# A change to a kernel

A Trainium2 kernel in Tile. Each change is traced through the code before it is run; then its result is given, and at the end why.

## The inputs

From the reference program:

~~~python
D_MODEL = 1024
BATCH = 1
SEQ = 512
DEPTH = 1
HEAD_DIM = 64
ROPE_THETA = 500000.0
ROT_DIM = HEAD_DIM // 4
Q_BLOCK = 128
NEG_INF = -1e30
DIFF_HEADS = 4
DIFF_QK_DIM = HEAD_DIM
DIFF_V_DIM = 2 * HEAD_DIM
MLA_HEADS = 8
MLA_Q_RANK = 384
MLA_KV_RANK = 256
MLA_NOPE_DIM = 64
MLA_ROPE_DIM = 32
MLA_V_DIM = 64
DIL_PATTERNS = ((128, 1), (512, 4), (2048, 16))
DIL_GROUPS = len(DIL_PATTERNS)
DIL_HEADS = 4
DIL_QK_DIM = HEAD_DIM
DIL_V_DIM = 2 * HEAD_DIM
BRANCH_A = DIFF_HEADS * DIFF_V_DIM
BRANCH_B = MLA_HEADS * MLA_V_DIM
BRANCH_C = DIL_HEADS * DIL_V_DIM
N_BRANCHES = 3
IN_SIZES = (DIFF_HEADS * 2 * DIFF_QK_DIM, DIFF_HEADS * 2 * DIFF_QK_DIM, DIFF_HEADS * DIFF_V_DIM,
            MLA_Q_RANK, MLA_KV_RANK, MLA_ROPE_DIM,
            DIL_GROUPS * DIL_HEADS * DIL_QK_DIM, DIL_GROUPS * DIL_HEADS * DIL_QK_DIM,
            DIL_GROUPS * DIL_HEADS * DIL_V_DIM,
            N_BRANCHES * D_MODEL)
IN_WIDTH = int(sum(IN_SIZES))
N_EXPERTS = 16
TOP_K = 2
~~~

The reference program's inputs, by name, type and shape:

~~~text
x: float32 [1, 512, 1024]
positions: int32 [1, 512]
ln_in_g: float32 [1024]
ln_in_b: float32 [1024]
w_in: float32 [1, 1024, 8352]
b_gate: float32 [1, 3072]
lam_q1: float32 [1, 64]
lam_k1: float32 [1, 64]
lam_q2: float32 [1, 64]
lam_k2: float32 [1, 64]
diff_norm_g: float32 [1, 128]
mla_q_norm_g: float32 [1, 384]
mla_kv_norm_g: float32 [1, 256]
w_mla_qb: float32 [1, 384, 768]
w_mla_kvb: float32 [1, 256, 1024]
w_branch_a: float32 [1, 512, 1024]
w_branch_b: float32 [1, 512, 1024]
w_branch_c: float32 [1, 512, 1024]
w_out: float32 [1, 1024, 1024]
ln1_g: float32 [1, 1024]
ln1_b: float32 [1, 1024]
router_w: float32 [1024, 16]
router_bias: float32 [16]
w_exp_gate: float32 [1, 16, 1024, 256]
w_exp_up: float32 [1, 16, 1024, 256]
w_exp_down: float32 [1, 16, 256, 1024]
w_sh_gate: float32 [1, 1024, 256]
w_sh_up: float32 [1, 1024, 256]
w_sh_down: float32 [1, 256, 1024]
ln2_g: float32 [1, 1024]
ln2_b: float32 [1, 1024]
~~~

## The kernel

This version passes the check below. Parts that the changes do not touch are left out, as marked.

~~~python
import itertools
import math
from contextlib import ExitStack
import concourse.bass as bass
import concourse.tile as tile
from concourse import mybir
from concourse._compat import with_exitstack
import concourse._compat as _compat
def _warn_once_fixed(msg, *args, **kwargs):
    pass
_compat.warn_once_per_call_stack = _warn_once_fixed
_compat.log.warn_once_per_call_stack = _warn_once_fixed
# ... lines 13 to 19 left out
BF = mybir.dt.bfloat16
I32 = mybir.dt.int32
AF = mybir.ActivationFunctionType
OP = mybir.AluOpType
AX = mybir.AxisListType
PSUM = bass.MemoryType.PSUM
DRAM = bass.MemoryType.DRAM
D = 1024
S = 512
NT = 4
KB = 8
NE = 16
NL = 3
CAP = 128
ALPHA = 2.0 ** 0.25
LAM_INIT = 0.8 - 0.6 * math.exp(-0.0)
WCH = 2048
NEG = -1e30
THETA = 500000.0
# ... lines 39 to 45 stand in the diff
    def __getattr__(self, name):
        return lambda *a, **k: self.ops.append(lambda: getattr(self.engine, name)(*a, **k))
class Body:
    def __init__(self, ctx, tc, a, stop=None, dbg=None, cap=CAP):
        self.ctx, self.tc, self.nc, self.a = ctx, tc, tc.nc, a
        self.stop, self.dbg, self.cap = stop, dbg or {}, cap
        self.alt = 0
# ... lines 53 to 62 left out
    def recip_sqrt_steps(self, pool, v, eps, n):
# ... lines 64 to 67 left out
        nc.vector.tensor_scalar(ve, v, float(eps), None, op0=OP.add)
# ... lines 69 to 76 left out
        nc.vector.scalar_tensor_tensor(y, t, 1.5, y, op0=OP.add, op1=OP.mult)
# ... lines 78 to 84 left out
    def slot_tile(self, kind):
        n = self.wn[kind]
        self.wn[kind] = (n + 1) % sum(b[kind] for _, *b in self.wps)
        for pool, *b in self.wps:
            if n < b[kind]:
                return pool.tile([128, self.wlen], FR if kind in (1, 2) else F32, name=f"w{kind}", bufs=b[kind])
            n -= b[kind]
    def wpools(self, wlen, *pools):
        self.wlen, self.wps, self.wn = wlen, list(pools), [0, 0, 0, 0]
    def wstart(self, src, n, kind=0):
        raw = self.slot_tile(kind)
        self.nc.sync.dma_start(raw[:, :n], src)
        return raw
    def wsplit(self, raw, n, steps=1, eng=None):
        hi, lo = self.slot_tile(1), self.slot_tile(2)
        for i in range(0, n, n // steps):
            cs = slice(i, i + n // steps)
            self.split(hi[:, cs], lo[:, cs], raw[:, cs], eng)
# ... lines 103 to 105 left out
    def split(self, hi, lo, src, eng=None):
        nc = self.nc
        nc.scalar.activation(hi, src, AF.Copy)
        (eng or nc.vector).tensor_sub(lo, src, hi.bitcast(F32))
    def evac(self, out, src):
        self.alt ^= 1
        if self.alt:
            self.nc.scalar.activation(out, src, AF.Copy)
        else:
            self.nc.vector.tensor_copy(out, src)
    def mm_bank(self):
        return self.ps.tile([128, 512], F32, name="mm", bufs=2)
    def tr_bank(self):
        return self.ps.tile([128, 512], F32, name="tr", bufs=2)
    def sc_bank(self):
        return self.ps.tile([128, 512], F32, name="sc", bufs=2)
    def pv_bank(self):
        return self.ps.tile([128, 512], F32, name="pv", bufs=1)
    def consts(self):
        nc, tc, ctx = self.nc, self.tc, self.ctx
        cp = self.cp = ctx.enter_context(tc.tile_pool(name="consts", bufs=1))
# ... lines 127 to 129 left out
        self.ps = ctx.enter_context(tc.tile_pool(name="psum", bufs=1, space=PSUM))
# ... lines 131 to 134 left out
        nc.gpsimd.dma_start(self.inv, self.a["inv_freq"].to_broadcast([128, 24]))
        self.jp = cp.tile([128, 128], I32, name="jp")
        nc.gpsimd.iota(self.jp, pattern=[[1, 128]], base=0, channel_multiplier=-1)
        self.idf = cp.tile([128, 128], F32, name="idf")
        nc.vector.tensor_scalar(self.idf, self.jp, 0.0, None, op0=OP.is_equal)
        self.idr = cp.tile([128, 128], FR, name="idr")
        nc.vector.tensor_scalar(self.idr, self.jp, 0.0, None, op0=OP.is_equal)
    def rope_tables(self):
# ... lines 143 to 152 left out
        v.tensor_tensor(f["ang"], posf[:, :, None].to_broadcast(sh), inv[:, None, :].to_broadcast(sh), op=OP.mult)
        def rnd(out, src, scale):
            v.tensor_scalar(out, src, scale, None, op0=OP.mult)
            v.tensor_scalar(out, out, 12582912.0, None, op0=OP.add)
            v.tensor_scalar(out, out, -12582912.0, None, op0=OP.add)
# ... lines 158 to 177 left out
        v.tensor_scalar(f["t"], f["t"], -1.0, math.pi / 2, op0=OP.mult, op1=OP.add)
# ... lines 179 to 181 left out
    def masks(self):
        nc, cp = self.nc, self.cp
        dm = self.jp
        mk = cp.tile([128, 9, 128], BF, name="mk")
# ... lines 186 to 204 left out
    def vectors(self):
# ... lines 206 to 217 left out
        nc.gpsimd.dma_start(lam, a["lam"].to_broadcast([128, 256]))
# ... lines 219 to 221 left out
        nc.vector.reduce_sum(sm, pr, axis=AX.X)
# ... lines 223 to 225 left out
        nc.vector.tensor_scalar(self.nlam, self.nlam, -LAM_INIT, None, op0=OP.add)
# ... lines 227 to 230 left out
    def ln_norm(self, pool, x, gb):
        nc = self.nc
        st = pool.tile([128, 2, 6], F32, name="ln_st", bufs=2)
        for i in range(2):
            nc.vector.bn_stats(st[:, i, :], x[:, i * 512:(i + 1) * 512])
        mv = pool.tile([128, 2], F32, name="ln_mv", bufs=2)
        nc.vector.bn_aggr(mv, st)
# ... lines 238 to 240 left out
        nc.scalar.activation(x, x, AF.Identity, scale=rs, bias=nm)
        nc.vector.tensor_mul(x, x, gb[:, 0])
        nc.gpsimd.tensor_add(x, x, gb[:, 1])
    def to_T(self, x, c, hi, lo):
        nc = self.nc
        for g in range(2):
            p = self.tr_bank()
            for k in range(4):
                kb = 4 * g + k
                nc.tensor.transpose(p[:, k * 128:(k + 1) * 128], x[:, kb * 128:(kb + 1) * 128], self.idf)
# ... lines 251 to 253 left out
    def ln_in(self):
        nc, tc, a = self.nc, self.tc, self.a
        self.xctx = ExitStack()
        xp = self.xctx.enter_context(tc.tile_pool(name="xnT", bufs=1, side="right", reuse_waits="tile"))
# ... lines 258 to 261 left out
        self.xn_dram = self.dp.tile([NT, 128, D], F32, name="xn_dram")
        with tc.tile_pool(name="ln0", bufs=1) as lp:
            xs = []
            xin = a["x"].rearrange("(i c) d -> c i d", c=NT)
            for c in range(NT):
                xt = lp.tile([128, D], F32, name="x_in", bufs=NT)
                nc.sync.dma_start(xt, xin[c])
                xs.append(xt)
            gb = lp.tile([128, 2, D], F32, name="gb")
            nc.sync.dma_start(gb, a["ln_in"].to_broadcast([128, 2 * D]))
# ... lines 272 to 276 left out
    def proj(self, src, ncols, use):
# ... lines 278 to 280 left out
        for c2 in range(2):
            p = self.mm_bank().rearrange("p (c n) -> p c n", c=2)
# ... lines 283 to 289 left out
    def rope(self, q, nh, off, half, coff):
        g = self.nc.gpsimd
        sh = [128, NT, nh, half]
        cs = self.cos[:, :, None, coff:coff + half].to_broadcast(sh)
        sn = self.sin[:, :, None, coff:coff + half].to_broadcast(sh)
        x1 = q[:, :, :, off:off + half]
        x2 = q[:, :, :, off + half:off + 2 * half]
        t = [self.qp.tile([128, 128], F32, name=f"rt{i}", bufs=1)[:, :NT * nh * half]
             .rearrange("p (c h d) -> p c h d", c=NT, h=nh) for i in range(4)]
        g.tensor_tensor(t[0], x1, cs, op=OP.mult)
        g.tensor_tensor(t[1], x2, sn, op=OP.mult)
        g.tensor_tensor(t[2], x2, cs, op=OP.mult)
        g.tensor_tensor(t[3], x1, sn, op=OP.mult)
        g.tensor_tensor(x1, t[0], t[1], op=OP.subtract)
# ... lines 304 to 395 left out
        for half in range(2):
# ... lines 397 to 430 left out
        nc.scalar.activation(sq, sq, AF.Exp, scale=-0.5)
        nc.vector.scalar_tensor_tensor(o, o, self.dng, sq, op0=OP.mult, op1=OP.mult)
        nc.gpsimd.dma_start(self.out_dram[h], o)
    def latent_proj(self, i):
# ... lines 435 to 441 left out
        def use(c2, p):
            cs = slice(2 * c2, 2 * c2 + 2)
# ... lines 444 to 501 left out
    def attn_b(self, pr, i, prj):
        nc = self.nc
        qf, kf, V = prj
        scale = 96 ** -0.5
# ... lines 506 to 515 left out
        for half in range(2):
# ... lines 517 to 541 left out
    def attn_c(self, h, q, k, Vs):
        nc = self.nc
        pv = self.pv_bank()
        for half in range(2):
# ... lines 546 to 582 left out
            for l in range(2):
                c = 2 * half + l
# ... lines 585 to 592 left out
        else:
            o = self.E()[:, :S]
            nc.scalar.activation(o, pv, AF.Copy)
# ... lines 596 to 617 left out
    def gm_bank(self):
        return self.ps.tile([128, 512], F32, name="gm", bufs=1)
    def gate(self, e, j):
# ... lines 621 to 623 left out
        p = self.gm_bank()
# ... lines 625 to 627 left out
        nc.scalar.activation(t, p, AF.Tanh, scale=0.5, bias=self.hbg[:, n:n + 1])
# ... lines 629 to 638 left out
    def branch_mm(self, p, j, w, outs, ks):
        cs = slice(j % 2 * 128, (j % 2 + 1) * 128)
        w = [t[:, :1024].rearrange("p (k n) -> p k n", k=4) for t in w]
        for k in ks:
            self.mm3(p, w[0][:, k, cs], w[1][:, k, cs], *outs[k], k == 0, k == 3)
    def gated(self, p, t, u=None):
        self.nc.vector.scalar_tensor_tensor(t, t, 1.0, p, op0=OP.add, op1=OP.mult)
        if u is not None:
            self.nc.gpsimd.tensor_add(t, t, u)
    def store_branch(self, e):
        nc = self.nc
        outs = [self.branch_out(e, k) for k in range(4)]
        for j in range(8):
# ... lines 652 to 659 left out
            p = self.gm_bank()
# ... lines 661 to 663 left out
    def last_branch(self):
# ... lines 665 to 667 left out
        banks = [self.mm_bank, self.mm_bank, self.gm_bank, self.mm_bank, self.mm_bank, self.sc_bank, self.sc_bank,
                 self.gm_bank]
        def begin(j):
# ... lines 671 to 676 left out
            else:
                g[j] = [self.ap.tile([128, S], F32, name="gt", bufs=2) for _ in range(2)]
# ... lines 679 to 684 left out
        for j in range(8):
            self.branch_mm(p[j], j, w[j // 2], outs, range(3, 4))
            t, u = g[j]
            nc.vector.scalar_tensor_tensor(t, t, 1.0, p[j], op0=OP.add, op1=OP.mult)
            (nc.vector if j > 5 else nc.gpsimd).tensor_add(t, t, u)
            nc.scalar.activation(self.xh[:, j], t, AF.Copy, scale=0.5)
# ... lines 691 to 694 left out
    def mix(self):
# ... lines 696 to 700 left out
        xp = pool("x1")
        self.x1 = [xp.tile([128, D], F32, name=f"x1{c}") for c in range(NT)]
        self.wp = pool("w2")
        self.wpools(WCH, (self.wp, 3, 4, 4, 1))
        self.yp = pool("ys")
# ... lines 706 to 708 left out
        self.gb1 = pool("gb1", gctx).tile([128, 2, D], F32, name="gb1")
        with tc.manual_schedule():
            raw = [self.wstart(a["w_out"][q], WCH) for q in range(2)]
            for c in range(NT):
                nc.sync.dma_start(self.x1[c], self.xn_dram[c])
            raw += [self.wstart(a["w_out"][q], WCH) for q in range(2, 4)]
            nc.sync.dma_start(self.gb1, a["ln1"].to_broadcast([128, 2 * D]))
        W = {}
        self.st = [self.lnp.tile([128, 4, 6], F32, name=f"st{c}") for c in range(NT)]
        def wout(q):
            W[q] = [t.rearrange("p (k n) -> p k n", k=KB) for t in self.wsplit(raw[q], WCH, 1 if q else 4)]
        def part(q, c):
            p = self.mm_bank()
# ... lines 722 to 725 left out
            xs = self.x1[c][:, q * 256:(q + 1) * 256]
            nc.vector.scalar_tensor_tensor(xs, xs, ALPHA, p[:, :256], op0=OP.mult, op1=OP.add)
            nc.vector.bn_stats(self.st[c][:, q], xs)
        wout(0)
        wout(1)
        for c in range(NT):
            part(0, c)
        wout(2)
        for c in range(NT):
            part(1, c)
        wout(3)
        self.moe_loads()
        self.rest = lambda: self.region(part, gctx, pool)
    def region(self, part, gctx, pool):
        nc, a = self.nc, self.a
        shw, xT, ps, hs, hT, oh, ix = [], {}, {}, {}, {}, {}, {}
        self.xg, self.eraw, self.eW, self.rs1 = {}, {}, {}, {}
        raw = [self.wstart(a["w_sh"][k], WCH, k // 2 * 3) for k in range(3)]
        self.estart(0, range(2))
        self.estart(1, range(1))
        def token(t, n):
            if t == "P":
                part(n // 10, n % 10)
# ... lines 749 to 754 left out
            elif t == "T":
                xT[n] = self.x_T(self.x1[n], self.xp2 if n == 2 else None)
            elif t == "R":
                nc.scalar.dma_start(self.x1_dram[n * 128:(n + 1) * 128], self.x1[n])
                self.ln1_logits(n, *xT[n])
            elif t == "b":
# ... lines 761 to 764 left out
                self.estart(0, range(2, 3))
                self.estart(1, range(1, 3))
                self.estart(2, range(2))
            elif t == "c":
                gctx.close()
                self.ep = pool("ex", side="right")
# ... lines 771 to 774 left out
            elif t in "GMN":
                if t != "N":
                    ps[n] = self.mm_bank()
                self.ffn_in(*xT[n], shw, ps[n], range(*{"G": (0, 8), "M": (0, 4), "N": (4, 8)}[t]))
                if n == 2 and t != "M":
# ... lines 780 to 782 left out
                    self.estart(2, range(2, 3))
# ... lines 784 to 787 left out
            elif t == "D":
                x = self.x1[n]
                def use(half, y):
                    xs = x[:, half * 512:(half + 1) * 512]
                    nc.vector.scalar_tensor_tensor(xs, xs, ALPHA, y, op0=OP.mult, op1=OP.add)
# ... lines 793 to 801 left out
            elif t == "o":
                oh[n] = self.gather_oh(n)
            elif t == "i":
                self.xg[n] = self.gather_rows(self.gather_ix(oh.pop(n)))
            elif t == "m":
                self.moe_consts()
            elif t == "X":
                self.exT = {0: self.x_T(self.xg.pop(0))}
# ... lines 810 to 814 left out
        self.run(ORDER)
    def run(self, order):
        for s in order.split():
            self.token(s[0], int(s[1:] or 0))
    def token(self, t, n):
        self.region_step(t, n)
    def estart(self, e, ks):
        self.eraw.setdefault(e, {}).update({k: self.wstart(self.a["w_exp"][e, k], WCH, k // 2 * 3) for k in ks})
    def esplit(self, e, k, eng=None):
        self.eW.setdefault(e, {})[k] = self.wsplit(self.eraw[e][k], WCH, eng=eng)
    def moe_loads(self):
        nc, a, rp = self.nc, self.a, self.lnp
        self.rw = rp.tile([128, KB, 16], F32, name="rw")
        nc.gpsimd.dma_start(self.rw, a["router_w"])
        self.rb = rp.tile([128, NE], F32, name="rb")
        nc.gpsimd.dma_start(self.rb, a["router_bias"].to_broadcast([128, NE]))
    def moe_consts(self):
        nc, rw, rp = self.nc, self.rw, self.lnp
        self.rhl = rp.tile([128, KB, 32], FR, name="rhl")
        nc.vector.tensor_copy(self.rhl[:, :, 0:16], rw)
        nc.vector.tensor_sub(self.rhl[:, :, 16:32], rw, self.rhl[:, :, 0:16].bitcast(F32))
        self.lg = rp.tile([128, NT, NE], F32, name="lg")
        it = self.xp.tile([128, 256], F32, name="h", bufs=2)[:, :128].bitcast(I32)
        nc.gpsimd.iota(it, pattern=[[1, 128]], base=1, channel_multiplier=0)
        self.itf = rp.tile([128, 128], F32, name="itf")
# ... lines 840 to 845 stand in the diff
        nc.vector.tensor_scalar(self.pw, self.itf[:, :NE], -1.0, NE + 1.0, op0=OP.mult, op1=OP.add)
        self.eb = rp.tile([128, NE], F32, name="eb")
        nc.vector.tensor_scalar(self.eb, self.itf[:, :NE], float(CAP), -float(CAP), op0=OP.mult, op1=OP.add)
        self.tk = rp.tile([128, NT, 2], BF, name="tk")
        pi = rp.tile([128, 1], I32, name="pi")
        nc.gpsimd.iota(pi, pattern=[[0, 1]], base=0, channel_multiplier=1)
        for c in range(NT):
            nc.vector.tensor_copy(self.tk[:, c, 0:1], pi)
            nc.vector.memset(self.tk[:, c, 1:2], 128.0 * c)
        self.x1_dram = self.dp.tile([S, D], F32, name="x1_dram")
        self.ys_dram = self.dp.tile([(NE - NL) * CAP, D], F32, name="ys_dram")
    def ln1_norm(self, c):
        nc, x = self.nc, self.x1[c]
        mv = self.lnp.tile([128, 2], F32, name="ln_mv", bufs=2)
        nc.vector.bn_aggr(mv, self.st[c])
# ... lines 861 to 864 left out
    def ln1_apply(self, c):
        nc, x = self.nc, self.x1[c]
        rs, nm = self.rs1[c]
        for i in range(2):
            cs = slice(i * 512, (i + 1) * 512)
            nc.scalar.activation(x[:, cs], x[:, cs], AF.Identity, scale=rs, bias=nm)
    def ln1_scale(self, c):
        nc, x, gb = self.nc, self.x1[c], self.gb1
        for i in range(2):
            cs = slice(i * 512, (i + 1) * 512)
            nc.vector.tensor_mul(x[:, cs], x[:, cs], gb[:, 0, cs])
            (nc.vector if c == NT - 1 else nc.gpsimd).tensor_add(x[:, cs], x[:, cs], gb[:, 1, cs])
    def ln1_logits(self, c, xh, xl):
        nc = self.nc
        p = self.pv_bank()
# ... lines 880 to 885 left out
    def route(self, tiles):
        nc, v = self.nc, self.nc.vector
        n = len(tiles)
        ts = slice(tiles[0], tiles[0] + n)
        new = self.lnp.tile
        def R(*sh):
            self.cnt = getattr(self, "cnt", 0) + 1
            return new([128, *sh], F32, name=f"r{self.cnt}")
        if tiles[0] == 0:
            for k in ("rs", "o1", "o2", "sel"):
                setattr(self, k, new([128, NT, NE], BF if k == "sel" else F32, name="r_" + k))
        s, o1, o2 = [t[:, ts] for t in (self.rs, self.o1, self.o2)]
        b = R(n, NE)
        nc.scalar.activation(s, self.lg[:, ts], AF.Exp, scale=-1.0)
        v.tensor_scalar(s, s, 1.0, None, op0=OP.add)
        v.reciprocal(s, s)
        v.tensor_add(b, s, self.rb[:, None, :].to_broadcast([128, n, NE]))
        g = b.rearrange("p c (g k) -> p (c g) k", k=4)
        P = R(4 * n, 6)
# ... lines 905 to 907 left out
        gs, pen = R(n, 4), R(n, 4)
        v.reduce_max(gs.rearrange("p c g -> p (c g)"), P, axis=AX.X)
        def first_max(o, src, m, op=OP.is_equal, scale=None):
            sh = list(src.shape)
            w = self.pw[:, None, :sh[2]].to_broadcast(sh)
            mx = R(n)
            if n == 1:
                v.reduce_max(mx, src, axis=AX.X)
                v.scalar_tensor_tensor(o[:, 0], src[:, 0], mx, self.pw[:, :sh[2]], op0=OP.is_equal, op1=OP.mult)
                v.reduce_max(mx, o, axis=AX.X)
                v.tensor_scalar(o[:, 0], o[:, 0], mx, scale, op0=op, op1=OP.mult if scale else OP.bypass)
                return
            v.reduce_max(mx, src, axis=AX.X)
            v.tensor_tensor(o, src, mx[:, :, None].to_broadcast(sh), op=OP.is_equal)
            v.tensor_tensor(o, o, w, op=OP.mult)
            v.reduce_max(mx, o, axis=AX.X)
            v.tensor_tensor(o, o, mx[:, :, None].to_broadcast(sh), op=op)
            if scale:
                v.tensor_scalar(o, o, scale, None, op0=OP.mult)
        first_max(pen, gs, None, OP.not_equal, -1e30)
        v.tensor_tensor(g, g, pen.rearrange("p c g -> p (c g)")[:, :, None].to_broadcast([128, 4 * n, 4]), op=OP.add)
        first_max(o1, b, None)
        v.scalar_tensor_tensor(b, o1, -3e30, b, op0=OP.mult, op1=OP.add)
        first_max(o2, b, None)
        v.tensor_add(self.sel[:, ts], o1, o2)
    def route_ranks(self):
        nc, v, sel = self.nc, self.nc.vector, self.sel
        p = self.pv_bank()
# ... lines 936 to 942 left out
        self.rkm = self.lnp.tile([128, NT, NE], F32, name="r_rkm")
        v.scalar_tensor_tensor(self.rkm.rearrange("p a b -> p (a b)"), p[:, :64], 1.0,
                               sel.rearrange("p a b -> p (a b)"), op0=OP.add, op1=OP.mult)
        self.rk = self.lnp.tile([128, 5, NE], F32, name="r_rk")
        nc.scalar.activation(self.rk.rearrange("p a b -> p (a b)"), p[:, :80], AF.Copy)
    def route_late(self):
# ... lines 949 to 951 left out
        def R(*sh, dt=F32):
            self.cnt += 1
            return self.lnp.tile([128, *sh], dt, name=f"r{self.cnt}")
        ok, se, u = R(NT, NE), R(NT, NE), R(NT, NE)
        v.tensor_scalar(ok, rk, float(self.cap), None, op0=OP.is_lt)
        far = R(NT, NE)
        v.tensor_copy(far, ok)
        v.memset(far[:, :, NE - NL:], 0.0)
        v.tensor_add(se, rk, self.eb[:, None, :].to_broadcast([128, NT, NE]))
        v.tensor_mul(se, se, far)
        w = [R(NT), R(NT)]
        self.slot = []
        for k, o in enumerate((o1, o2)):
            v.tensor_mul(u, o, s)
            v.reduce_sum(w[k], u, axis=AX.X)
            v.tensor_mul(u, o, se)
            f, i = R(NT), R(NT, dt=I32)
            v.reduce_sum(f, u, axis=AX.X)
            v.tensor_copy(i, f)
            self.slot.append(i)
        tot = R(NT)
# ... lines 973 to 975 left out
        self.wlast = R(NL, NT)
        for k, o in enumerate((o1, o2)):
            v.tensor_mul(w[k], w[k], tot)
            l = self.wlast if k == 0 else R(NL, NT)
            lt = l.rearrange("p e c -> p c e")
            v.tensor_mul(lt, o[:, :, NE - NL:], ok[:, :, NE - NL:])
            v.tensor_tensor(lt, lt, w[k][:, :, None].to_broadcast([128, NT, NL]), op=OP.mult)
            if k:
                v.tensor_add(self.wlast, self.wlast, l)
            v.tensor_mul(u, o, far)
            f = R(NT)
# ... lines 987 to 992 stand in the diff
        for k, o in enumerate((o1, o2)):
            v.tensor_mul(u, o, ok)
            v.tensor_tensor(u, u, w[k][:, :, None].to_broadcast([128, NT, NE]), op=OP.mult)
            if k == 0:
                v.tensor_copy(ov, u)
            else:
                v.tensor_add(ov, ov, u)
        self.over_dram = self.dp.tile([NE, 128, NT], F32, name="over_dram")
        g.dma_start(self.over_dram.rearrange("e p c -> p e c"), over)
        m, self.most = R(1), R(1, dt=I32)
        v.reduce_max(m, self.rk[:, 4], axis=AX.X)
        v.tensor_copy(self.most, m)
    def tick(self, n=1):
        for op in self.late[:n]:
# ... lines 1007 to 1013 stand in the diff
    def gather_ix(self, oh):
        p = self.pv_bank()
        for c in range(NT):
            self.nc.tensor.matmul(p[:, :2], oh[:, c], self.tk[:, c], start=(c == 0), stop=(c == NT - 1))
        return p
    def gather_rows(self, p):
        nc = self.nc
        f = self.ep.tile([128, 1], F32, name="ixf", bufs=3)
# ... lines 1022 to 1028 stand in the diff
    def x_T(self, x, pool=None):
        xh, xl = [(pool or self.xp).tile([128, KB, 128], FR, name=n, bufs=1 if pool else 2) for n in ("xgh", "xgl")]
        self.to_T(x, 0, xh, xl)
        return xh, xl
    def ffn_in(self, xh, xl, W, p=None, kbs=range(KB)):
        p = self.mm_bank() if p is None else p
        for kb in kbs:
# ... lines 1036 to 1044 left out
    def ffn_hT(self, h):
        nc = self.nc
        t = self.tr_bank()
        for k in range(2):
            nc.tensor.transpose(t[:, k * 128:(k + 1) * 128], h[:, k * 128:(k + 1) * 128], self.idf)
        hT = self.xp.tile([128, 2, 128], F32, name="hT", bufs=6)
        nc.scalar.activation(hT, t[:, :256].rearrange("p (a b) -> p a b", a=2), AF.Copy)
        return hT
    def ffn_out(self, hT, w, use):
        w = w.rearrange("p (k n) -> p k n", k=2)
        for half in range(2):
            y = self.sc_bank()
            cs = slice(half * 512, (half + 1) * 512)
            for k in range(2):
                self.nc.tensor.matmul(y, hT[:, k], w[:, k, cs], start=k == 0, stop=k == 1)
            use(half, y)
    def ffn(self, xh, xl, W, use):
        self.ffn_out(self.ffn_hT(self.ffn_act(self.ffn_in(xh, xl, W))), W[2], use)
    def ffn_weights(self, src):
        return [self.wload(src[i], WCH) for i in range(2)] + [self.wstart(src[2], WCH, 3)]
    def overflow(self):
        nc, a = self.nc, self.a
        for (c, half), y in self.yt.items():
            nc.vector.tensor_copy(self.x1[c][:, half * 512:(half + 1) * 512], y)
        free = itertools.cycle(self.yt.values())
        self.mm_bank = self.tr_bank = self.sc_bank = lambda: next(free)
        with self.tc.For_i(0, NE, 1) as e:
            g = self.ep.tile([128, NT], F32, name="over_g", bufs=1)
# ... lines 1073 to 1079 stand in the diff
                    xs = self.x1[c][:, half * 512:(half + 1) * 512]
                    nc.vector.scalar_tensor_tensor(xs, y, g[:, c:c + 1], xs, op0=OP.mult, op1=OP.add)
                self.ffn(xh, xl, W, use)
        out = a["out"].rearrange("(i c) d -> c i d", c=NT)
        for c in range(NT):
            x, st = self.x1[c], self.lnp.tile([128, 2, 6], F32, name="ln_st", bufs=2)
            halves = [x[:, h * 512:(h + 1) * 512] for h in range(2)]
            for h in range(2):
                nc.vector.bn_stats(st[:, h], halves[h])
            self.all(self.ln_chain(x, st, halves))
            self.all(self.ln_scale(x, self.gb2, out[c], False))
    def experts(self):
        nc = self.nc
        xg, W, split = self.xg, self.eW, self.esplit
        xT, hT = self.exT, {}
        self.yl, self.ohT, self.wsl, self.yt = {}, {}, {}, {}
        def out(e):
            if e >= NE - NL:
                t = self.slot_tile(1 if e == NE - 1 else 2)
                hi, lo = self.yl[e] = (t[:, :D], t[:, D:])
                w = self.wsl[e]
                def use(half, y):
                    cs = slice(half * 512, (half + 1) * 512)
                    nc.scalar.activation(hi[:, cs], y, AF.Copy, scale=w)
                    nc.vector.scalar_tensor_tensor(lo[:, cs], y, w, hi[:, cs].bitcast(F32), op0=OP.mult,
                                                   op1=OP.subtract)
            else:
                ys = self.yp.tile([128, D], F32, name="ys", bufs=2)
                def use(half, y):
                    nc.scalar.activation(ys[:, half * 512:(half + 1) * 512], y, AF.Copy)
            self.ffn_out(hT.pop(e), self.eraw[e][2], use)
            if e < NE - NL:
                nc.gpsimd.dma_start(self.ys_dram[e * CAP:(e + 1) * CAP], ys)
# ... lines 1113 to 1121 stand in the diff
            if nxt and e:
# ... lines 1123 to 1136 stand in the diff
                self.combine(rows, range(2))
            h = self.ffn_act(p)
            self.tick()
            if nxt is None:
                self.combine(rows, range(2, 3))
            if nxt:
                xT[nxt] = self.x_T(xg.pop(nxt))
            if e:
# ... lines 1145 to 1156 stand in the diff
            self.to_tokens(0, half)
        out(NE - 1)
        self.combine(rows, range(3, NT))
        self.ln2()
    def back(self):
        rows = []
        for c in range(NT):
            ys = self.slot_tile(3 if c == 1 else 0).rearrange("p (k n) -> p k n", k=2)
            for k in range(2):
                self.nc.gpsimd.indirect_dma_start(
                    out=ys[:, k], out_offset=None, in_=self.ys_dram,
                    in_offset=bass.IndirectOffsetOnAxis(ap=self.slot[k][:, c:c + 1], axis=0))
            rows.append(ys)
        return rows
    def combine(self, rows, tiles):
        nc = self.nc
        for c in tiles:
            x = self.x1[c]
            for k in range(2):
                y, w = rows[c][:, k], self.w[k][:, c:c + 1]
                if c == NT - 1:
                    nc.scalar.activation(y, y, AF.Copy, scale=w)
# ... lines 1179 to 1202 stand in the diff
        y = self.yt.get((c, half))
        for e in range(NE - NL, NE - 1) if y is None else ():
            for part in self.yl[e]:
                if y is None:
                    bank = (self.gm_bank, self.pv_bank, self.mm_bank, self.mm_bank, self.sc_bank, self.sc_bank,
                            self.tr_bank, self.tr_bank)[2 * c + half]
                    y = self.yt[c, half] = bank()
                nc.tensor.matmul(y, self.ohT[e][:, ts], part[:, cs], start=e == NE - NL and part is self.yl[e][0],
                                 stop=False)
        if end:
            nc.tensor.matmul(y, self.idf, self.x1[c][:, cs], start=False, stop=False)
            for i, part in enumerate(self.yl[NE - 1]):
                nc.tensor.matmul(y, self.ohT[NE - 1][:, ts], part[:, cs], start=False, stop=i == 1)
        return y
    def ln2(self):
        nc, gb = self.nc, self.gb2
        out = self.a["out"].rearrange("(i c) d -> c i d", c=NT)
        chain, scale = {}, {}
        for c in range(NT + 1):
            small, big = chain.get(c - 1, iter(())), scale.get(c - 2, iter(()))
            if c < NT:
                if c % 2 == 0:
                    xo = self.slot_tile(2).bitcast(F32).rearrange("p (c n) -> p c n", c=2)
                st = self.lnp.tile([128, 2, 6], F32, name="ln_st", bufs=2)
                chain[c] = self.ln_chain(xo[:, c % 2], st, [self.yt.get((c, h)) or self.to_tokens(c, h) for h in range(2)])
                scale[c] = self.ln_scale(xo[:, c % 2], gb, out[c], c == NT - 1)
            for half in range(2):
                if c < NT:
                    y = self.to_tokens(c, half, True)
                    self.step(small, 2)
                    nc.vector.bn_stats(st[:, half, :], y)
                    self.step(big, 1)
                    self.step(small, 2)
                else:
                    self.step(small, 2)
                    self.step(big, 1)
            self.step(small, 99)
            self.step(big, 99)
        self.step(scale[NT - 1], 99)
    def all(self, ops):
        for _ in ops:
            pass
    def step(self, ops, n):
        for _ in range(n):
            next(ops, None)
    def ln_chain(self, o, st, y):
        nc = self.nc
        mv = self.lnp.tile([128, 2], F32, name="ln_mv", bufs=2)
        nc.vector.bn_aggr(mv, st)
        yield
        rs = yield from self.recip_sqrt_steps(self.lnp, mv[:, 1:2], 1e-5, 1)
        nm = self.lnp.tile([128, 1], F32, name="ln_nm", bufs=2)
        nc.vector.scalar_tensor_tensor(nm, mv[:, 0:1], -1.0, rs, op0=OP.mult, op1=OP.mult)
        for i in range(2):
            nc.scalar.activation(o[:, i * 512:(i + 1) * 512], y[i], AF.Identity, scale=rs, bias=nm)
    def ln_scale(self, x, gb, out, last):
        nc = self.nc
        for i in range(2):
            cs = slice(i * 512, (i + 1) * 512)
            nc.vector.tensor_mul(x[:, cs], x[:, cs], gb[:, 0, cs])
            (nc.vector if last else nc.gpsimd).tensor_add(x[:, cs], x[:, cs], gb[:, 1, cs])
            if last:
                nc.sync.dma_start(out[:, cs], x[:, cs])
# ... lines 1266 to 1290 left out
def layout(inp):
    import numpy as np
    i = {k: np.asarray(v) for k, v in inp.items()}
    r = {}
    r["x"] = i["x"].reshape(S, D)
# ... lines 1296 to 1298 left out
    r["ln_in"] = np.stack([i["ln_in_g"], i["ln_in_b"]]).reshape(1, 2 * D)
    w = i["w_in"][0].reshape(KB, 128, -1)
    def blk(*parts):
        b = np.concatenate([w[:, :, o:o + n] for o, n in parts], axis=2)
# ... lines 1303 to 1321 left out
    r["w_mla"] = np.concatenate([qb.transpose(2, 1, 0, 3).reshape(4, 128, 576), kvb], axis=2)
# ... lines 1323 to 1330 left out
    r["ln1"] = np.stack([i["ln1_g"][0], i["ln1_b"][0]]).reshape(1, 2 * D)
    r["ln2"] = np.stack([i["ln2_g"][0], i["ln2_b"][0]]).reshape(1, 2 * D)
    r["router_w"] = i["router_w"].reshape(KB, 128, NE).transpose(1, 0, 2).reshape(128, KB * NE)
    r["router_bias"] = i["router_bias"].reshape(1, NE)
    def gated(g, u, d):
        n = g.shape[0]
        gu = np.concatenate([g, u], axis=2).reshape(n, 2, 4, 128, 512).transpose(0, 1, 3, 2, 4).reshape(n, 2, 128, WCH)
        d = d.reshape(n, 1, 2, 128, D).transpose(0, 1, 3, 2, 4).reshape(n, 1, 128, WCH)
        return np.concatenate([gu, d], axis=1)
    r["w_sh"] = gated(i["w_sh_gate"], i["w_sh_up"], i["w_sh_down"])[0]
    r["w_exp"] = gated(i["w_exp_gate"][0], i["w_exp_up"][0], i["w_exp_down"][0])
    return {k: np.ascontiguousarray(v) for k, v in r.items()}
def kernel(**inputs):
# ... lines 1344 to 1348 left out
    for name, v in layout(inputs).items():
        arrays[f"in_{name}"] = v
        aps[name] = nc.dram_tensor(f"in_{name}", v.shape, mybir.dt.from_np(v.dtype), kind="ExternalInput").ap()
    aps["out"] = nc.dram_tensor("out_0", (S, D), F32, kind="ExternalOutput").ap()
# ... lines 1353 to 1355 left out
    return np.asarray(r.results[0]["out_0"]).reshape(1, S, D)
~~~

## The check

Each version is built for the chip and then run in the instruction-level simulator with its race detector on. The run must end, and the outputs must be finite and agree with the reference within bounds. A version can fail by a data race, a semaphore race, a deadlock, NaN or inf, wrong values, a read of memory that it has not written, or a refusal by the build. The simulator fills memory that was never written with NaN and refuses most reads of bytes that still belong to an earlier tile. Tile gives a tile its slot at its first write; tiles of one tag take their slots in the order in which the code first writes them, while other ready work may be reordered; a deadlock over slots is found when the kernel is built. The race detector takes semaphore waits and drains, with what follows from them, as order. Queue order serves between TensorE's matmuls and transposes, except in the row-tile case below; on another engine it does not order a compute instruction's write after an earlier compute instruction's read, whatever the distance. It also counts as data races, when nothing orders them, two engines on one PSUM bank and 32-partition quadrant, reads included; two matmuls from different row tiles of one tiling mode into one bank and quadrant; and two Pool instructions in which different Q7 cores both read or both write the same 16 partitions, the cores being counted from each operand's start partition. A wait on an engine's compute instruction covers its earlier compute instructions. Most reads of SBUF or PSUM bytes last written under another tensor's name are refused, padding included.

## Change 1, to the kernel above

~~~diff
--- before.py
+++ after.py
@@ -39,7 +39,10 @@
 PLAN = "P0 P1 S0 A0 P2 S2 A1 P3 P4 S3 A2 P5 S5 A3 L0 L1 L2 N T Q0 H0 H1 Q1 H2 H3 Q2 H4 H5 Q3 H6 H7 P6 P7 S6 P8 S7 P9 C0 P10 S9 P11 S10 P12 C1 P13 S12 P14 S13 P15 C2 P16 S15 P17 S16 C3"
 ORDER = ("u0 m u1 P20 P21 P30 a0 A0 P22 g0 P31 a1 A1 P23 g1 P32 T0 a2 A2 P33 b g2 a3 T1 A3 R0 M0 g3 R1 c T2 s0 N0 R2 f0 s1 T3 M1 R3 r N1 M2 f1 "
          "h0 N2 k o0 M3 i0 f2 h1 o1 N3 i1 S10 X f3 h2 S11 h3")
+E0 = 99
 AFTER = {0: "o2 i2", 2: "D0", 4: "D1", 6: "D2", 8: "D3"}
+def AHEAD(e):
+    return [e + 3] if e < E0 else [e + 3, e + 4] if e == E0 else [e + 4]
 class Recorder:
     def __init__(self, engine, ops):
         self.engine, self.ops = engine, ops
@@ -840,6 +843,8 @@
         nc.gpsimd.tensor_copy(self.itf, it)
         self.Lm = rp.tile([128, 128], BF, name="Lm")
         nc.vector.tensor_scalar(self.Lm, self.jp, 0.0, None, op0=OP.is_gt)
+        self.idb = rp.tile([128, 128], BF, name="idb")
+        nc.vector.tensor_scalar(self.idb, self.jp, 0.0, None, op0=OP.is_equal)
         self.on = rp.tile([128, 128], BF, name="on")
         nc.vector.memset(self.on, 1.0)
         self.pw = rp.tile([128, NE], F32, name="pw")
@@ -987,6 +992,12 @@
             v.reduce_sum(f, u, axis=AX.X)
             v.tensor_mul(f, f, w[k])
             self.w.append(f)
+        self.wl3 = R(NL, NT, 3, dt=BF)
+        for i in range(3):
+            part = self.wl3[:, :, :, i]
+            v.tensor_copy(part, self.wlast)
+            if i < 2:
+                v.tensor_sub(self.wlast, self.wlast, part)
         over = R(NE, NT)
         v.tensor_scalar(ok, ok, -1.0, 1.0, op0=OP.mult, op1=OP.add)
         ov = over.rearrange("p e c -> p c e")
@@ -1007,7 +1018,7 @@
             op()
         self.late = self.late[n:]
     def gather_oh(self, e):
-        oh = self.ep.tile([128, NT, 128], BF, name="ohx", bufs=2)
+        oh = self.ep.tile([128, NT, 128], BF, name="ohx", bufs=1)
         self.nc.vector.tensor_tensor(oh, self.itf[:, None, :].to_broadcast([128, NT, 128]),
                                      self.rkm[:, :, e, None].to_broadcast([128, NT, 128]), op=OP.is_equal)
         return oh
@@ -1022,7 +1033,7 @@
         nc.vector.reduce_sum(f, p[:, :2], axis=AX.X)
         ix = self.ep.tile([128, 1], I32, name="ix", bufs=3)
         nc.vector.tensor_copy(ix, f)
-        xg = self.ep.tile([128, D], F32, name="xg", bufs=3)
+        xg = self.ep.tile([128, D], F32, name="xg", bufs=4)
         nc.gpsimd.indirect_dma_start(out=xg, out_offset=None, in_=self.x1_dram,
                                      in_offset=bass.IndirectOffsetOnAxis(ap=ix[:, :1], axis=0))
         return xg
@@ -1073,7 +1084,7 @@
             nc.sync.dma_start(g, self.over_dram[bass.ds(e, 1)].rearrange("e p c -> p (e c)"))
             W = self.ffn_weights([a["w_exp"][bass.ds(e, 1), i].rearrange("e p n -> p (e n)") for i in range(3)])
             for c in range(NT):
-                x = self.ep.tile([128, D], F32, name="xg", bufs=3)
+                x = self.ep.tile([128, D], F32, name="xg", bufs=4)
                 nc.sync.dma_start(x, self.x1_dram[c * 128:(c + 1) * 128])
                 xh, xl = self.x_T(x)
                 def use(half, y):
@@ -1113,9 +1124,10 @@
         self.route_late()
         for e in range(NE):
             nxt = e + 1 if e + 1 < NE else None
-            oh = None
             if e + 3 < NE:
-                self.estart(e + 3, range(3))
+                self.estart(e + 3, range(2))
+            if 3 <= e + 2 < NE:
+                self.estart(e + 2, range(2, 3))
             if e == NE - 2:
                 rows = self.back()
             p = self.ffn_in(*xT.pop(e), W[e])
@@ -1123,14 +1135,13 @@
                 for k in range(2):
                     split(nxt, k)
                     self.tick()
-            if e + 3 < NE:
-                oh = self.gather_oh(e + 3)
-                self.tick()
+            ohs = [(n, self.gather_oh(n)) for n in AHEAD(e) if n < NE]
+            self.tick()
             self.run(AFTER.get(e, ""))
             if e == NE - 2:
                 self.last_T(e, ohw)
             if e in (NE - 3, NE - 2):
-                ohw = self.last_oh(2 * e - NE + 3)
+                ohw = self.gather_oh(2 * e - NE + 3)
             if nxt is None:
                 self.gb2 = self.slot_tile(1).bitcast(F32).rearrange("p (k n) -> p k n", k=2)
                 nc.sync.dma_start(self.gb2, self.a["ln2"].to_broadcast([128, 2 * D]))
@@ -1145,12 +1156,12 @@
                 out(e - 1)
             hT[e] = self.ffn_hT(h)
             self.tick()
-            if oh is not None:
-                xg[e + 3] = self.gather_rows(self.gather_ix(oh))
+            for n, oh in ohs:
+                xg[n] = self.gather_rows(self.gather_ix(oh))
             if e in (NE - 3, NE - 2):
                 self.last_T(2 * e - NE + 3, ohw)
             if e == NE - 3:
-                ohw = self.last_oh(e + 1)
+                ohw = self.gather_oh(e + 1)
             if e == 10:
                 self.tick(99)
         for half in range(2):
@@ -1179,24 +1190,18 @@
                     nc.gpsimd.tensor_add(x, x, y)
                 else:
                     nc.vector.scalar_tensor_tensor(x, y, w, x, op0=OP.mult, op1=OP.add)
-    def last_oh(self, e):
-        oh = self.yp.tile([128, NT, 128], F32, name="ohw", bufs=1)
-        self.nc.vector.tensor_tensor(oh, self.itf[:, None, :].to_broadcast([128, NT, 128]),
-                                     self.rkm[:, :, e, None].to_broadcast([128, NT, 128]), op=OP.is_equal)
-        return oh
     def last_T(self, e, oh):
         nc = self.nc
         p, q = self.pv_bank(), self.gm_bank()
         for c in range(NT):
-            nc.tensor.transpose(p[:, c * 128:(c + 1) * 128], oh[:, c], self.idf)
-        for c in range(NT):
-            nc.tensor.matmul(q[:, :1], oh[:, c], self.wlast[:, e - NE + NL, c, None], start=c == 0, stop=c == NT - 1)
+            nc.tensor.matmul(p[:, c * 128:(c + 1) * 128], oh[:, c], self.idb, start=True, stop=True)
+            nc.tensor.matmul(q[:, :3], oh[:, c], self.wl3[:, e - NE + NL, c], start=c == 0, stop=c == NT - 1)
         if not self.ohT:
             self.ohs = self.slot_tile(0).bitcast(FR).rearrange("p (e n) -> p e n", e=4)
         self.ohT[e] = self.ohs[:, e - NE + NL]
         nc.scalar.activation(self.ohT[e], p, AF.Copy)
         self.wsl[e] = self.lnp.tile([128, 1], F32, name="wsl", bufs=NL)
-        nc.vector.tensor_copy(self.wsl[e], q[:, :1])
+        nc.vector.reduce_sum(self.wsl[e], q[:, :3], axis=AX.X)
     def to_tokens(self, c, half, end=False):
         nc = self.nc
         ts, cs = slice(c * 128, (c + 1) * 128), slice(half * 512, (half + 1) * 512)
~~~

### Trace

1. Hunks in order.
   - Constants: `E0 = 99` and `AHEAD(e)` are added; `AFTER` stays `{0: "o2 i2", ...}`.
   - `moe_consts`: new BF tile `idb`, [128,128], in `lnp`.
   - `route_late`: new BF tile `wl3`, [128,3,4,3]; `wlast` is reduced in place.
   - `gather_oh`: tag `ohx` goes from `bufs=2` to `bufs=1`.
   - `gather_rows` and `overflow`: tag `xg` goes from 3 to 4.
   - `experts`: loads of part 2 are moved to expert e+2; one-hots come from the list `ohs`; `last_oh` is replaced by `gather_oh`.
   - `last_T`: transposes become matmuls with `idb`; the weight column becomes three columns of `wl3`, summed by `reduce_sum`. Banks pv and gm are used as before.

2. `AHEAD` for real e. With `E0 = 99`, e = 0..15 always satisfies `e < E0`, so the list is `[e + 3]`, filtered by `n < NE`. At e=0 it is [3], at e=7 it is [10], at e=12 it is [15], and at e=13..15 it is empty. This gives the same experts as the old `if e + 3 < NE`. The two-expert case never runs.

3. `idb`. It is written by `tensor_scalar(self.idb, self.jp, 0.0, None, op0=OP.is_equal)`, just as `Lm` is built from `jp`. `jp` holds column minus partition, so the result is the identity, exact in bf16. The write comes in token `m`, long before `last_T`; the tile is named and read under the same name.

4. `wl3`. `R(NL, NT, 3, dt=BF)` uses the local `R(*sh, dt=F32)`, so the shape is [128,3,4,3]. `part` is [128,3,4], matching `wlast`. The loop writes i=0, subtracts, writes i=1, subtracts, writes i=2; all 36 elements are written. Three bf16 parts carry about 24 bits of the weight, and the one-hot is exact in bf16. Is the old `wlast` read again afterwards? Its only reader was `last_T`, which now reads `wl3`, and no other printed line takes it. The values hold.

5. `last_T` shapes. `p[:, c*128:(c+1)*128]` takes `oh[:, c].T @ idb`, the transposed one-hot in fp32, 512 columns, one bank. Each of the four matmuls has `start=True`; per the Trainium skill's PSUM page, a first matmul clears written bits over the bank but leaves the data, and nothing accumulates in p, so the earlier blocks survive. q is another bank, with its own group of four over 3 columns, `start=c == 0`. Interleaving p and q therefore disturbs neither. `reduce_sum` reads one PSUM tensor on VectorE, which is legal.

6. Weight loads. At e=0: `estart(3, range(2))`, and `3 <= 2` is false. At e=1: parts 0 and 1 of expert 4, then part 2 of expert 3. At e=13: no e+3, part 2 of expert 15. Region loads covered part 2 of experts 0, 1 and 2 (`self.estart(2, range(2, 3))` is the last). Reader: `out(e-1)` at iteration e reads `eraw[e-1][2]`; expert 3's is read at e=4 and loaded at e=1. Kind 3 still turns over in expert order. Every read has an earlier write.

7. `ohx` with one slot, region part. `ORDER` has "o0 M3 i0 ... o1 N3 i1". The first one-hot is written by `o0` and read by the `gather_ix(oh.pop(n))` of `i0`, before `o1` writes. One slot serves these two.

8. `ohx` at the tail. e=13: `gather_oh(2*13-16+3)` = 13, read by `last_T(13, ohw)`, and then `gather_oh(14)`. e=14: `last_T(14, ohw)`, then `gather_oh(15)`, then `last_T(15, ohw)`. The one from e=12 (expert 15) is consumed by `gather_ix` at the end of e=12. Again each is read before the next is written, so one slot is enough here.

9. `ohx` at e=0. The order of the code is:
   - `ohs = [(n, self.gather_oh(n)) for n in AHEAD(e) if n < NE]` writes the one-hot of expert 3;
   - `self.run(AFTER.get(e, ""))` runs "o2 i2": `oh[n] = self.gather_oh(n)` writes the one-hot of expert 2, then `i2` reads it in `gather_ix`;
   - after `ffn_act`, `x_T` and `ffn_hT`, `for n, oh in ohs: xg[n] = self.gather_rows(self.gather_ix(oh))` reads the one-hot of expert 3.
   
   So expert 3's tile is still unread when expert 2's must be written. Under `bufs=2` both were live at once. Question: with one slot, can the machine finish expert 3's read first?

10. Following that. Expert 3's `ohx` is written first in the code, so it takes the slot. Expert 2's first write waits until expert 3's tile is released, which requires the four matmuls of `gather_ix` for expert 3. Those write a tile from `self.pv_bank()`, tag `pv`, `bufs=1`. Expert 2's `gather_ix` takes its `pv` tile earlier in the code, so expert 2's `pv` is first written before expert 3's. But that first write is the matmul reading expert 2's one-hot. The chain is:
    - write oh(2) waits for the release of oh(3);
    - release of oh(3) waits for matmul pv(3);
    - pv(3) waits for pv(2) to be written and released;
    - pv(2) waits for oh(2).
    
    This is a closed cycle. Reordering ready work does not open it, because neither matmul is ready and tiles of one tag keep code order.

11. Could something avoid the overlap? `AFTER` still holds key 0 with "o2 i2", and `AHEAD(0)` yields 3 with 3 < 16. `self.tick()` between them runs only recorded late operations and cannot read a Python-held `oh`. The `i` token passes `oh.pop(2)`, not expert 3's. Both tiles come from `self.ep` under the name `ohx`, so they share the one slot. Nothing printed breaks the cycle.

12. Remaining places, briefly. `xg` at 4 only adds room: one more slot of 4096 bytes. The `ohx` cut gives back 1024 bytes and the removed `ohw` 2048 bytes in `yp`; `idb` costs 256 and `wl3` 96 (72 of data). The pools' full sums cannot be formed because pool lines are left out. `over` and the `far` computations are untouched.

13. Weighing. The arithmetic, the new bf16 operands and the load order hold up. The one-slot `ohx` fails at the first expert on every schedule: two one-hots are live together, with the later one needed first. The build's slot assignment should find this before any simulation, so the forecast is a deadlock over slots.

Verdict before the run: it deadlocks (chance of passing: 4 in 100).

### Result

The version deadlocked.

~~~text
DeadlockException: Deadlock detected!
Tile w0_9003 (needed by I-9004, InstDMACopy from kernel.py::99) is waiting for a slot of tag 'w0' (without tag= or offset=, a tile's tag is its name) of pool 'w2' (bufs=3); all of that tag's slots are held by w0_8477, w0_8479, w0_8917.
Tile ohx_8949 (needed by I-8950, InstTensorTensor from kernel.py::1022) is waiting for a slot of tag 'ohx' (without tag= or offset=, a tile's tag is its name) of pool 'ex' (bufs=1); all of that tag's slots are held by ohx_8946.
If the tiles on a line above must be live at the same time, raise bufs= for their tag or give some of them another tag.
  line 1358, in kernel: with tile.TileContext(nc, schedule_with_timeline_sim=True) as tc:
~~~

## Trying a fix

Steps 9 and 10 found this fault: `ohx_8946`, expert 3's one-hot, holds the only slot of pool `ex`, and `ohx_8949`, expert 2's, waits in I-8950. The `w0_9003` line is a later weight load from `wstart`, likely held up behind that cycle. Expert 2's pair must run first.

~~~diff
--- before.py
+++ after.py
@@ -1136,7 +1136,7 @@
                     split(nxt, k)
                     self.tick()
+            self.run(AFTER.get(e, ""))
             ohs = [(n, self.gather_oh(n)) for n in AHEAD(e) if n < NE]
             self.tick()
-            self.run(AFTER.get(e, ""))
             if e == NE - 2:
                 self.last_T(e, ohw)
~~~

At e=0, `o2 i2` now writes and reads expert 2's one-hot before expert 3's is written, and the `pv` tiles follow the same order, so one `ohx` slot suffices. At e=2, 4, 6 and 8 the D tokens merely precede the one-hot, which shares no data with them. The remaining risks are the space for four `xg` tiles, since pool totals are partly left out, and a separate shortage of `w0` slots. Both look smaller than the closed cycle. Chance of passing: 82 in 100.

The patched version passed the check.

The run confirms that the order of the two one-hots was the fault and that the `w0` wait went with it; the patched version was not run on a chip. Not "the only slot of pool `ex`": it is tag `ohx`'s only slot. The patch cures the fault and gives up writing expert 3's one-hot before `o2 i2`. That the D tokens share no data with the one-hot rests in part on lines 793 to 801, which are left out. The list `ohs` would make two one-hots before any read in the code if `E0` lay between 0 and 11.

## Why change 1 failed

The deciding rule is in the check: a tile takes its slot at its first write, tiles of one tag in code order, and with one slot the earlier tile must have had its last read. Here that read, the matmuls of expert 3's `gather_ix`, could not be moved ahead, because their `pv` tile comes after the `pv` tile of expert 2, whose matmuls need the waiting one-hot. The kernel before the change wrote expert 3's and expert 2's one-hots in the same order; `bufs=2` protected it there.

On a chip. The build stops while the instructions are being ordered, so no program exists and nothing reaches a chip.

The trace in hindsight. The forecast was right, by the real cause. Steps 9 and 10 decided it: both hold, and the message and the passing run of the patched version bear them out.

The slot sizes (1024, 2048, 4096, 256 and 96 bytes) and the experts of each iteration recount correctly.

Step 11 rested partly on a guess: the lines that set up `self.late` are not printed. Step 12 left the pool totals open. The failing build stopped on slots and did not test the values and loads of steps 3 to 6; the patched version passed with them unchanged, though no run tested any of them alone.

The trace did not foresee the `w0` wait, which was gone once the order was mended.

To carry over. When a change lowers `bufs` to 1 for a tag, list its tiles in code order of first write and check that each one's last read can be done without anything that waits for the next one's first write, hooks such as `AFTER` included. In straight code, outside `If` and loops, it is enough that every access to the tile stands earlier in the code, if the other tags keep to the same rule. Where it stands later, it may still be moved ahead, unless it depends on the next tile, for example through data, through the order of another tag such as `pv` or through a fixed engine order, as under `tc.manual_schedule()`.
